# A change to a kernel

A Trainium2 kernel in Tile. Each change is traced through the code before it is run; then its result is given, and at the end why.

## The inputs

From the reference program:

~~~python
D_MODEL = 1024
BATCH = 1
SEQ = 512
DEPTH = 2
CTX_LEN = 256
GRID_W = 64
SGU_HEADS = 4
SGU_HEAD_DIM = 64
SGU_W = SGU_HEADS * SGU_HEAD_DIM
CHUNK = 128
FNET_GROUPS = 4
FNET_GROUP_DIM = 64
FNET_W = FNET_GROUPS * FNET_GROUP_DIM
MLA_HEADS = 4
QK_NOPE_DIM = 128
QK_ROPE_DIM = 64
QK_DIM = QK_NOPE_DIM + QK_ROPE_DIM
V_DIM = 128
Q_LORA = 256
KV_LORA = 128
MLA_W = MLA_HEADS * V_DIM
Q_BLOCK = 128
ROPE_THETA = 10000.0
OFF_U = 0
OFF_V = OFF_U + SGU_W
OFF_F = OFF_V + SGU_W
OFF_Q = OFF_F + FNET_W
OFF_KV = OFF_Q + Q_LORA
OFF_KR = OFF_KV + KV_LORA
IN_W = OFF_KR + QK_ROPE_DIM
MIX_W = SGU_W + FNET_W + MLA_W
N_EXPERTS = 16
EC_FACTOR = 2
D_EXPERT = 512
EPS = 1e-6
kernel_name = "hybrid_dit_sgu_fnet_mla_ecmoe"
_drawn_inputs = setup_inputs
def setup_inputs(seed: int = 0) -> dict:
    key = jax.random.key(seed)
    ks = jax.random.split(key, 22)
    def nrm(k, shape, scale):
        return jax.random.normal(k, shape, jnp.float32) * scale
    return {
        "x": nrm(ks[0], (BATCH, SEQ, D_MODEL), 1.0),
        "c": nrm(ks[1], (BATCH, D_MODEL), 1.0),
        "ctx": nrm(ks[2], (BATCH, CTX_LEN, D_MODEL), 1.0),
        "c_ctx": nrm(ks[3], (D_MODEL,), 1.0),
        "w_ada": nrm(ks[4], (DEPTH, D_MODEL, 6 * D_MODEL), 0.5 * D_MODEL ** -0.5),
        "b_ada": nrm(ks[5], (DEPTH, 6 * D_MODEL), 0.01),
        "w_in": nrm(ks[6], (DEPTH, D_MODEL, IN_W), D_MODEL ** -0.5),
        "sgu_norm": 1.0 + nrm(ks[7], (DEPTH, SGU_W), 0.01),
        "w_sgu": nrm(ks[8], (DEPTH, SGU_HEADS, CHUNK, CHUNK), CHUNK ** -0.5),
        "b_sgu": 1.0 + nrm(ks[9], (DEPTH, SGU_HEADS, CHUNK), 0.01),
        "q_lora_norm": 1.0 + nrm(ks[10], (DEPTH, Q_LORA), 0.01),
        "w_uq": nrm(ks[11], (DEPTH, Q_LORA, MLA_HEADS * QK_DIM), Q_LORA ** -0.5),
        "kv_lora_norm": 1.0 + nrm(ks[12], (DEPTH, KV_LORA), 0.01),
        "w_ukv": nrm(ks[13], (DEPTH, KV_LORA, MLA_HEADS * (QK_NOPE_DIM + V_DIM)), KV_LORA ** -0.5),
        "q_norm": 1.0 + nrm(ks[14], (DEPTH, QK_DIM), 0.01),
        "k_norm": 1.0 + nrm(ks[15], (DEPTH, QK_DIM), 0.01),
        "w_out": nrm(ks[16], (DEPTH, MIX_W, D_MODEL), MIX_W ** -0.5),
        "w_router": nrm(ks[17], (DEPTH, D_MODEL, N_EXPERTS), D_MODEL ** -0.5),
        "w_gate": nrm(ks[18], (DEPTH, N_EXPERTS, D_MODEL, D_EXPERT), D_MODEL ** -0.5),
        "w_up": nrm(ks[19], (DEPTH, N_EXPERTS, D_MODEL, D_EXPERT), D_MODEL ** -0.5),
        "w_down": nrm(ks[20], (DEPTH, N_EXPERTS, D_EXPERT, D_MODEL), D_EXPERT ** -0.5),
    }
def setup_inputs(seed=0):
    import zlib
    import numpy as np
    out = dict(_drawn_inputs(seed))
    spreads = {}
    factors = {'ctx': 4.679,
     'b_ada': 4.495,
     'sgu_norm': 8.0,
     'b_sgu': 8.0,
     'q_lora_norm': 8.0,
     'kv_lora_norm': 8.0,
     'q_norm': 8.0,
     'k_norm': 8.0}
    for name, (base, spread) in spreads.items():
        noise = np.random.default_rng([zlib.crc32(name.encode()), seed]).standard_normal(out[name].shape)
        drawn = base * np.exp(spread * noise) if base else spread * noise
        out[name] = __import__('jax').numpy.asarray(drawn.astype(out[name].dtype))
    for name, factor in factors.items():
        out[name] = (out[name] * factor).astype(out[name].dtype)
    return out
~~~

## The kernel

This version passes the check below. Parts that the changes do not touch are left out, as marked.

~~~python
import math
from contextlib import ExitStack
import numpy as np
import concourse.bass as bass
import concourse.tile as tile
from concourse import mybir
from concourse.masks import make_identity
from concourse._compat import with_exitstack
F32 = mybir.dt.float32
F32R = mybir.dt.float32r
BF16 = mybir.dt.bfloat16
I32 = mybir.dt.int32
U32 = mybir.dt.uint32
AF = mybir.ActivationFunctionType
OP = mybir.AluOpType
AX = mybir.AxisListType
PSUM = bass.MemoryType.PSUM
DRAM = bass.MemoryType.DRAM
EPS = 1e-6
NM = 258
PGW = 8 * NM
NPG = 18
NAW = 2
DEPTH_W = 4
NT4 = 6
NT2 = 7
FG2 = (3, 7)
FH = 1
PG = lambda l, p, a: p
AW = lambda l, p, a: a
A1 = lambda l, p, a: a if l else p
RP = {"W2": PG, "W3": AW, "four": AW, "Wuq": AW, "Wo": PG}
OV1 = 4
RQ = (0, 8, 8, 9)
OV2 = 0
XW = 4
KVS = lambda m, p, r, s, t: (m, p, r, s, t)
FS = 2
FG3 = 1
FX = 0
FQ = 1
FK = 2
@with_exitstack
def tile_hybrid_dit(ctx: ExitStack, tc: tile.TileContext, I: dict, out: bass.AP, mark=lambda s: None):
    nc = tc.nc
    D = 1024
    LT, CT = 4, 2
    NE = 16
    act, dve, pool, pe = nc.scalar, nc.vector, nc.gpsimd, nc.tensor
    cst = ctx.enter_context(tc.tile_pool(name="cst", bufs=1))
    pgp = ctx.enter_context(tc.tile_pool(name="pgp", bufs=NPG))
    wk = ctx.enter_context(tc.tile_pool(name="wk", bufs=2))
    st = ctx.enter_context(tc.tile_pool(name="st", bufs=4))
    ps = ctx.enter_context(tc.tile_pool(name="ps", bufs=1, space=PSUM))
    dr = ctx.enter_context(tc.tile_pool(name="dr", bufs=1, space=DRAM))
    uid = [0]
    def nm(s):
        uid[0] += 1
        return f"{s}{uid[0]}"
    def page(dt=F32):
        return pgp.tile([128, PGW], dt, tag="pg", name=nm("pg"), bufs=NPG)
    def awp(dt=F32):
        return pgp.tile([128, PGW], dt, tag="aw", name=nm("aw"), bufs=NAW)
    def psA():
        return ps.tile([128, 1024], F32, tag="A", name=nm("A"), bufs=2)
    def psB():
        return ps.tile([128, 512], F32, tag="B", name=nm("B"), bufs=4)
    def t4(dt=F32):
        return wk.tile([128, 1024], dt, tag="t4", name=nm("t4"), bufs=NT4)
    def t2(dt=F32):
        return wk.tile([128, 512], dt, tag="t2", name=nm("t2"), bufs=NT2)
    def small(w, dt=F32):
        return st.tile([128, w], dt, tag=f"s{w}", name=nm("s"), bufs=4 if w == 16 else 6)
    def ld(o, i):
        return nc.sync.dma_start(o, i)
    def f(ap):
        return ap.bitcast(F32)
    def copy(o, i, **k):
        act.activation(o, i, AF.Copy, **k)
    def sub(eng, lo, full, hi):
        eng.tensor_tensor(lo, full, f(hi), op=OP.subtract)
    def split(src, hi, lo, eng=None):
        copy(hi, src)
        sub(eng or dve, lo, src, hi)
    lastmm = [None]
    def mm(o, a, b, first, last):
        lastmm[0] = pe.matmul(o, a, b, start=first, stop=last, skip_group_check=True)
        return lastmm[0]
    def mm3(o, a, b, first, last):
        mm(o, a[0], b[0], first, False)
        mm(o, a[0], b[1], False, False)
        mm(o, a[1], b[0], False, last)
    def rms(o, ss, n):
        pool.tensor_scalar(o, ss, 1.0 / n, EPS, op0=OP.mult, op1=OP.add)
        e = mhalf[:, :o.shape[-1]]
        if len(o.shape) == 3:
            e = mhalf[:, :1].unsqueeze(1).to_broadcast(list(o.shape))
        pool.tensor_tensor(o, o, e, op=OP.pow)
    def sumsq(acc, src):
        j = t2(BF16) if src.shape[-1] <= 512 else wk.tile([128, 1024], BF16, tag="t2", name=nm("t2"), bufs=NT2)
        act.activation(j[:, :src.shape[-1]], src, AF.Square, accum_out=acc)
    ident = cst.tile([128, 128], F32, name="ident")
    make_identity(nc, ident)
    mhalf = cst.tile([128, 8], F32, name="mhalf")
    pool.memset(mhalf, -0.5)
    iota = cst.tile([128, 512], F32, name="iota")
    pool.iota(iota, pattern=[[1, 512]], base=0, channel_multiplier=0, allow_small_or_imprecise_dtypes=True)
    hcol = cst.tile([64, 1], F32, name="hcol")
    pool.memset(hcol[0:32], 0.0)
    pool.memset(hcol[32:64], 1.0)
    sel = cst.tile([128, 16], F32, name="sel")
    dve.tensor_tensor(sel, ident[:, 0:16], ident[:, 32:48], op=OP.add)
    dve.tensor_tensor(sel, sel, ident[:, 64:80], op=OP.add)
    dve.tensor_tensor(sel, sel, ident[:, 96:112], op=OP.add)
    ccol = cst.tile([128, 2, 8], F32, name="ccol")
    ld(ccol[:, 0, :], I["c"].rearrange("o (p j) -> p (o j)", j=8))
    ld(ccol[:, 1, :], I["c_ctx"].rearrange("(p j) -> p j", j=8))
    cT = cst.tile([128, 8, 32], F32, tag="k1", name="cT", bufs=1)
    pool.memset(cT, 0.0)
    act.activation(cT[:, :, 0:2].rearrange("p j s -> p s j"), ccol, AF.Silu)
    cols = {}
    rows = {}
    mod1 = {}
    mod2 = {}
    adps = {}
    def ada_load(l, hf, u, w):
        v = I["w_ada"][l].rearrange("(p j) n -> p j n", j=8)[:, 2 * u:2 * u + 2]
        for c in range(2):
            ld(w[:, 0:2048].rearrange("p (j c n) -> p j c n", j=2, c=2)[:, :, c],
               v[:, :, c * 1024 + hf * 512:c * 1024 + (hf + 1) * 512])
        return w
    def ada_half(l, hf, u, w, dep=None):
        if u == 0:
            adps[l, 0, hf] = psB()
        p = adps[l, 0, hf]
        for j in range(2):
            for q in range(4):
                x = mm(p[32 * q:32 * q + 32, 0:256], cT[:, 2 * u + j, :],
                       w[:, j * 1024 + q * 256:j * 1024 + (q + 1) * 256], u + j == 0, u + j == 4)
                if dep and j + q == 0:
                    after(x, dep)
        if u < 3:
            return
        if hf == 0:
            mod1[l] = cst.tile([128, 2, 48], F32, tag="mod1", name=f"mod1_{l}", bufs=2)
            mod2[l] = cst.tile([128, 2, 16], F32, tag="mod2", name=f"mod2_{l}", bufs=2)
        m = mod1[l]
        a = t2()
        copy(a[:, 0:256], p[:, 0:256])
        t = psB()
        for x in range(2):
            pe.transpose(t[:, x * 128:(x + 1) * 128], a[:, x * 128:(x + 1) * 128], ident)
        tv = t[:, 0:256].rearrange("p (b c r w) -> p b c r w", b=2, c=2, r=2)
        def part(v, c):
            return v.rearrange("p (c h r b) -> p c h b r", c=2, h=2, r=2)[:, c, hf]
        for s in range(2):
            for c in range(2):
                dve.tensor_tensor(part(m[:, s, 0:16], c), tv[:, :, c, :, s], part(cols[l][:, 7:23], c), op=OP.add)
        dve.tensor_scalar(m[:, :, 8 + 4 * hf:12 + 4 * hf], m[:, :, 8 + 4 * hf:12 + 4 * hf], 1.0, None, op0=OP.add)
    def ada_unit(l, g, j):
        if j == 0:
            adps[l, g] = psB()
        p = adps[l, g]
        w = awp()
        ld(w[:, 0:2048], I["w_ada"][l].rearrange("(p j) n -> p j n", j=8)[:, j, g * 2048:(g + 1) * 2048])
        for q in range(4):
            mm(p[32 * q:32 * q + 32, :], cT[:, j, :], w[:, q * 512:(q + 1) * 512], j == 0, j == 7)
        if j == 7:
            ada_finish(l, g)
# ... lines 170 to 203 left out
    def gate_b(g, l, which, s):
        for h in range(2):
            p = psB()
            for k in range(4):
                c = 16 + 8 * (which - 1) + 4 * h + k
                pe.transpose(p[:, k * 128:(k + 1) * 128], mod1[l][:, s, c:c + 1].to_broadcast([128, 128]), ident)
            if h:
                dve.tensor_copy(g[:, 512:1024], p)
            else:
                copy(g[:, 0:512], p)
    def gate_half(g, l, s):
        p = psB()
        for q in range(4):
            for k in range(4):
                c = 24 + 4 * (q % 2) + k
                mm(p[32 * q:32 * q + 32, k * 128:(k + 1) * 128], mod1[l][:, s, c:c + 1].to_broadcast([128, 32]),
                   ident, True, True)
        copy(g, p)
        return g
    def after(a, b):
        tc.add_manual_dep(a.ins, b.ins.name, mybir.DependencyInfo(mybir.DependencyClass.Sync,
                                                                  mybir.DependencyReason.DATA), reason="order")
    inflight = []
    def wload(o, i):
        d = ld(o, i)
        if len(inflight) >= DEPTH_W:
            after(d, inflight[-DEPTH_W])
        inflight.append(d)
    queue = []
    def fill(n):
        for _ in range(min(n, len(queue))):
            mark("+ada")
            queue.pop(0)()
            mark("-ada")
# ... lines 238 to 240 left out
    xc_d = dr.tile([256, 1024], F32, name="xc_d")
    xr_d = [dr.tile([512, 1024], F32, name="xr_d"), dr.tile([256, 1024], F32, name="xrc_d")]
    def load_cols(l):
        c = cst.tile([128, 71], F32, tag="colp", name=f"colp{l}", bufs=2)
        ld(c, I["colp"][l])
        cols[l] = c
    def load_rows(l, r, kn):
        def src(o, n):
            return bass.AP(tensor=I["rowp"].tensor, offset=I["rowp"].offset + l * 640 + o, ap=[[0, 128], [1, n]])
        ld(r, src(0, 512))
        ld(kn, src(512, 128))
        rows[l] = r
    def load_w(src, c0, n, scale=None, later=None, rp=page):
        K = src.shape[0] // 128
        kk = max(1, 2048 // n)
        W = []
        v = src.rearrange("(k p) n -> p k n", p=128)
        for i, k0 in enumerate(range(0, K, kk)):
            m = min(kk, K - k0)
            raw, hi, lo = rp(), page(F32R), page(F32R)
            rv = raw[:, 0:m * n].rearrange("p (k n) -> p k n", k=m)
            hm = m if later is None else m // 2
            for j in range(0, m, hm):
                ld(rv[:, j:j + hm], v[:, k0 + j:k0 + j + hm, c0:c0 + n])
            def fin(i=i, k0=k0, m=m, hi=hi, lo=lo, raw=raw, rv=rv):
                if scale is not None:
                    for j in range(m):
                        dve.tensor_scalar(rv[:, j], rv[:, j], scale[:, k0 + j:k0 + j + 1], None, op0=OP.mult)
                copy(hi[:, 0:m * n], raw[:, 0:m * n])
                sub(pool if i % 2 else dve, lo[:, 0:m * n], raw[:, 0:m * n], hi[:, 0:m * n])
            def part(j, eng, m=m, hi=hi, lo=lo, raw=raw):
                c = slice(j * n, (j + m // 2) * n)
                copy(hi[:, c], raw[:, c])
                sub(eng, lo[:, c], raw[:, c], hi[:, c])
# ... lines 275 to 282 left out
    def proj_k(o, H, L, a, W, k, K):
        mm3(o, (H[k][:, a * 128:(a + 1) * 128], L[k][:, a * 128:(a + 1) * 128]), W[k], k == 0, k == K - 1)
    def proj(o, H, L, a, W, fl=()):
        for k in range(len(W)):
            proj_k(o, H, L, a, W, k, len(W))
            if k in fl:
                fill(1)
    def steps(n, *stages):
        S = len(stages)
        def one(i):
            for z in range(S):
                if 0 <= i - z < n:
                    stages[z](i - z)
        return [lambda i=i: one(i) for i in range(n + S - 1)]
    def skew(n, *stages):
        for x in steps(n, *stages):
            x()
    def weave(*chains):
        todo = sorted(((j + 1) / len(c), i, j) for i, c in enumerate(chains) for j in range(len(c)))
        for _, i, j in todo:
            chains[i][j]()
    def rope(tab, src, a, dst, nh):
        cs, sn = tab[:, 0, a], tab[:, 1, a]
        b = t2()
        bv = b[:, 0:64 * nh].rearrange("p (h c z i) -> p h c z i", h=nh, c=2, z=2)
        sv = src.rearrange("p h (c z i) -> p h c z i", c=2, z=2)
        snv = sn.rearrange("p (c z i) -> p c z i", c=2, z=2)
        for z in range(2):
            for c in range(2):
                pool.tensor_tensor(bv[:, :, c, z], sv[:, :, c, 1 - z],
                                   snv[:, c, z].unsqueeze(1).to_broadcast([128, nh, 16]), op=OP.mult)
        dve.tensor_tensor(dst, src, cs.unsqueeze(1).to_broadcast([128, nh, 64]), op=OP.mult)
        dve.tensor_tensor(dst, dst, b[:, 0:64 * nh].rearrange("p (h e) -> p h e", h=nh), op=OP.add)
    def layer(l):
# ... lines 317 to 319 left out
        def tiles(ctx_too):
            return [(0, a) for a in range(LT)] + ([(1, a) for a in range(CT)] if ctx_too else [])
        mark("ln1")
        def ln1_load(s):
            n = CT if s else LT
            src = (c_d if s else x_d) if l == 0 else (xc_d if s else None)
            pgs = [page()[:, 0:2048].rearrange("p (a d) -> p a d", a=2) for _ in range(n // 2)]
            for a in range(n):
                if src is not None:
                    ld(pgs[a // 2][:, a % 2], src[a * 128:(a + 1) * 128, :])
            return pgs
        def ln1(s, pgs):
            n = CT if s else LT
            ss, r = small(4), small(4)
            for a in range(n):
                xa = xi = pgs[a // 2][:, a % 2]
                if l and s == 0:
                    xi = xres[a // 2][:, a % 2]
                sumsq(ss[:, a:a + 1], xi)
                rms(r[:, a:a + 1], ss[:, a:a + 1], D)
                dve.tensor_scalar(xa, xi, r[:, a:a + 1], None, op0=OP.mult)
        w1f = []
        if l == 0:
            load_cols(0)
            xl = ln1_load(0)
            wa = [ada_load(0, 0, u, page()) for u in range(4)]
            W1 = load_w(win, 768, 448, later=w1f)
            wb = [ada_load(0, 1, u, page()) for u in range(4)]
            xcx = ln1_load(1)
            ln1(0, xl)
# ... lines 350 to 360 left out
        HS = {}
        raws = {}
        pgl, pgc = page(), page()
        rope_t = pgc[:, 1024:1536].rearrange("p (c a d) -> p c a d", c=2, a=4)
        krs = pgc[:, 1536:1920].rearrange("p (i e) -> p i e", i=6)
# ... lines 366 to 390 left out
        def ht(s, i):
            mark("ht")
            if s not in HS:
                n = CT if s else LT
                HS[s] = ([], [])
                hl[s] = [page(F32R) for _ in range(n // 2)], [page(F32R) for _ in range(n // 2)]
            ht_step(s, xcx if s else xl, *hl[s], i)
        def g1(s, i):
            mark("ht")
            n = CT if s else LT
            nq = 0 if (last and s) else 256
            if s not in acc:
                if s:
                    acc[s] = [psB()[:, 0:nq + 192] for _ in range(2)]
# ... lines 405 to 411 left out
        def g1_post(s):
            n = CT if s else LT
            nq = 0 if (last and s) else 256
            for a in range(n):
                dst = (pgc if s else pgl)[:, a * 384:(a + 1) * 384]
                src = acc[s][a]
                dve.tensor_copy(dst[:, 256 - nq:384], src[:, 0:nq + 128])
                copy(krs[:, a + 4 * s], src[:, nq + 128:nq + 192])
                raws[s, a] = dst
        def squares(o, src, junk):
            n = src.shape[1]
            jv = junk[:, 0:n * src.shape[2]].rearrange("p (a e) -> p a e", a=n)
            act.activation(jv, src, AF.Square)
            return dve.reduce_sum(o, jv, axis=AX.X)
        def g1_sq(s):
            n = CT if s else LT
            rv3 = (pgc if s else pgl)[:, 0:384 * n].rearrange("p (a e) -> p a e", a=n)
            sl = slice(4 * s, 4 * s + n)
            squares(sskv[:, sl], rv3[:, :, 256:384], t2())
            if not (last and s):
                squares(ssq[:, sl], rv3[:, :, 0:256], t4())
            return squares(sskr[:, sl], krs[:, sl], t2())
        def consts():
            load_rows(l, pgl[:, 1536:2048], pgc[:, 1920:2048])
            ld(rope_t, I["rope"].rearrange("c (a p) d -> p c a d", p=128))
        if l == 0:
            def adb(u):
                mark("+ada")
                ada_half(0, 1, u, wb[u], lastmm[0])
                mark("-ada")
# ... lines 442 to 458 left out
            g1(0, 3)
            W2 = load_w(win, 0, 512, later=w2f, rp=RP["W2"](l, page, awp))
            consts()
            fill(FS)
# ... lines 463 to 468 left out
        else:
            ht(0, 0)
            consts()
            for k in range(8):
                if k < 7:
                    ht(0, k + 1)
                if k == 3:
                    W2 = load_w(win, 0, 512, later=w2f, rp=RP["W2"](l, page, awp))
                g1(0, k)
        rv, sv = small(8), small(8)
        up, vhi, vlo = page(), page(F32R), page(F32R)
        upv = up[:, 0:1536].rearrange("p (i e) -> p i e", i=6)
        vhv = vhi[:, 0:1536].rearrange("p (i e) -> p i e", i=6)
# ... lines 482 to 523 left out
        mark("G2")
        W3 = load_w(win, 512, 256, rp=RP["W3"](l, page, awp))
        g2(1, 1)
        for j in range(2, npair):
            g2(j, 0)
            g2(j, 1)
        mark("G3")
        fhi, flo = page(F32R), page(F32R)
        fhv = fhi[:, 0:1536].rearrange("p (i e) -> p i e", i=6)
        flv = flo[:, 0:1536].rearrange("p (i e) -> p i e", i=6)
# ... lines 534 to 543 left out
        cTp = {}
        kvpg = page(F32R)
        for s in (0, 1):
            n = CT if s else LT
            w = n * 128
            q_too = not (last and s)
            if q_too:
                rms(rq[:, 4 * s:4 * s + n], ssq[:, 4 * s:4 * s + n], 256)
# ... lines 552 to 558 left out
            def tpose(ft, hi, lo):
                t = psB()
                for a in range(n):
                    pe.transpose(t[:, a * 128:(a + 1) * 128], raws[s, a][:, ft * 128:(ft + 1) * 128], ident)
                split(t[:, 0:w], hi, lo)
                cTp[s, ft] = (hi, lo)
            if q_too:
                qpg = page(F32R)
                for ft in range(2):
                    tpose(ft, qpg[:, ft * w:(ft + 1) * w], qpg[:, (2 + ft) * w:(3 + ft) * w])
# ... lines 569 to 581 left out
        def lhs(s, ft, a):
            h_, l_ = cTp[s, ft]
            return h_[:, a * 128:(a + 1) * 128], l_[:, a * 128:(a + 1) * 128]
        yT = {}
        def ypages(s, k0, k1):
            n = CT if s else LT
            w = n * 128
            per = 1024 // w
            for k in range(k0, k1):
                if (k - k0) % per == 0:
                    p = page(F32R)
                o = ((k - k0) % per) * 2 * w
                yT[s, k] = (p[:, o:o + w], p[:, o + w:o + 2 * w])
        mark("sgu")
        ni = 4 if last else 6
        wsr = t2()
        dp = page(F32R)
        wsp = dp[:, 1024:2048]
        ld(wsr.rearrange("q (h p) -> q h p", h=4), I["w_sguT"][l].rearrange("h q p -> q h p"))
        split(wsr, wsp[:, 0:512], wsp[:, 512:1024])
        yav = upv
        def sgu_g(hp):
            mark("sgu")
            for z in range(2):
                t = psB()
                h = 2 * hp + z
                tv = t[:, 0:64 * ni].rearrange("p (i e) -> p i e", i=ni)
                mm3(tv, (wsp[:, h * 128:(h + 1) * 128], wsp[:, 512 + h * 128:512 + (h + 1) * 128]),
                    (vhv[:, 0:ni, h * 64:(h + 1) * 64], vlv[:, 0:ni, h * 64:(h + 1) * 64]), True, True)
                dve.scalar_tensor_tensor(yav[:, 0:ni, h * 64:(h + 1) * 64], tv, cols[l][:, h:h + 1],
                                         upv[:, 0:ni, h * 64:(h + 1) * 64], op0=OP.add, op1=OP.mult)
        def sgu_t(s):
            mark("sgu")
            n = CT if s else LT
            ypages(s, 0, 4)
            for k in range(2):
                t = psB()
                for a in range(n):
                    pe.transpose(t[:, a * 128:(a + 1) * 128], yav[:, 4 * s + a, k * 128:(k + 1) * 128], ident)
                split(t[:, 0:n * 128], *yT[s, k])
        mark("four")
        tr, th, tl = RP["four"](l, page, awp)(), page(F32R), page(F32R)
        ld(tr[:, 0:PGW].rearrange("p (c a m) -> p c a m", c=2, a=4), I["dftn"].rearrange("c (a p) m -> p c a m", p=128))
        copy(th, tr)
# ... lines 626 to 629 left out
        def tab(c, a, s):
            o = (c * 4 + a) * NM
            return [z[:, o:o + NM] if s == 0 else z[:, o:o + 260:2] for z in (th, tl)]
        def four_t1(s, T1, hf):
            mark("four")
            n = CT if s else LT
            m2 = 258 if s == 0 else 130
            d = T1[:, hf * 4 * m2:(hf + 1) * 4 * m2].rearrange("p (z c w) -> p z c w", z=2, c=2)
            for c in range(2):
                t = psB()
                for a in range(n):
                    i = 4 * s + a
                    mm3(t[:, 0:m2], (fhv[:, i, hf * 128:(hf + 1) * 128], flv[:, i, hf * 128:(hf + 1) * 128]),
                        tab(c, a, s), a == 0, a == n - 1)
                split(t[:, 0:m2], d[:, 0, c, 0:m2], d[:, 1, c, 0:m2])
        def four_y(s, T1, hf):
            mark("four")
            n = CT if s else LT
            N = n * 128
# ... lines 649 to 656 left out
            M = N // 2
# ... lines 658 to 663 left out
        for s in streams:
            def mk(s=s):
                T1s[s] = dp[:, 1024:PGW] if s else page(F32R)
                four_t1(s, T1s[s], 0)
            xs_ += [mk, lambda s=s: four_t1(s, T1s[s], 1)]
        for s in streams:
            xs_ += [lambda s=s: four_y(s, T1s[s], 0), lambda s=s: four_y(s, T1s[s], 1)]
        mark("Q")
        Wuq = load_w(I["w_uq"][l], 0, 768, cols[l][:, 4:6], rp=RP["Wuq"](l, page, awp))
        escl = {}
        qt_ = tiles(not last)
        qps, qns, qrs = {}, {}, {}
        ssq2 = st.tile([128, 6, 4], F32, tag="ssq2", name=nm("ssq2"), bufs=1)
        es_all = st.tile([128, 6, 4], F32, tag="es", name=nm("es"), bufs=1)
        lazy = {}
        def lp(key, n=1):
            if key not in lazy:
                lazy[key] = [page(F32R) for _ in range(n)]
            return lazy[key] if n > 1 else lazy[key][0]
        def tviews(s, isk):
            if s == 0:
                P = lp(("L", isk), 3)
# ... lines 686 to 690 left out
            P, CR = lp(("C", isk)), lp("CR")
# ... lines 692 to 695 left out
        def transposed6(src, s, a, isk):
# ... lines 697 to 700 left out
            if s == 0:
                PL = lp(("L", isk), 3)
                d = [PL[z][:, 0:2048].rearrange("p (u w) -> p u w", u=4)[:, :, c] for z in range(2)]
                e = [PL[2][:, z * 1024:(z + 1) * 1024].rearrange("p (u w) -> p u w", u=2)[:, :, c] for z in range(2)]
            else:
                PC, CR = lp(("C", isk)), lp("CR")
# ... lines 707 to 711 left out
        def q_mm(i):
            mark("Q")
            s, a = qt_[i]
            t = psA()
            for k in range(2):
                for h in range(2):
                    mm3(t[:, h * 512:h * 512 + 384], lhs(s, k, a),
                        (Wuq[k][0][:, h * 384:(h + 1) * 384], Wuq[k][1][:, h * 384:(h + 1) * 384]), k == 0, k == 1)
            qps[i] = t
# ... lines 721 to 735 left out
        def q_rope(i):
            s, a = qt_[i]
            if s == 0:
                rope(rope_t, qrs[i][:, 0:256].rearrange("p (h e) -> p h e", h=4), a,
                     qns[i][:, 512:768].rearrange("p (h e) -> p h e", h=4), 4)
        def q_t(i):
            s, a = qt_[i]
            transposed6(qns[i], s, a, 0)
        qs_ = steps(len(qt_), q_mm, q_post, q_rope, q_t)
        def addfill(c, n):
            return [lambda x=x: (x(), fill(n)) for x in c]
        QT, KT = {}, {}
        def q_end():
            nqt = len(qt_)
            rms(es_all[:, 0:nqt], ssq2[:, 0:nqt], 192)
            pool.tensor_scalar(es_all[:, 0:nqt], es_all[:, 0:nqt], 192.0 ** -0.5, 0.0, op0=OP.mult, op1=OP.add)
            for s in streams:
                QT[s] = tviews(s, 0)
        mark("kv")
        Vp = {}
        def kv_setup():
            wkr = t4()
            wkp = lp("wk")
            ld(wkr, I["w_ukv"][l])
            dve.tensor_scalar(wkr, wkr, cols[l][:, 6:7], None, op0=OP.mult)
            split(wkr, wkp[:, 0:1024], wkp[:, 1024:2048])
        ssk = st.tile([128, 6, 4], F32, tag="ssk", name=nm("ssk"), bufs=1)
        rk = st.tile([128, 6, 4], F32, tag="rk", name=nm("rk"), bufs=1)
# ... lines 764 to 766 left out
        def kv_mm(i):
            mark("kv")
            s, a = kt_[i]
            t = psA()
            wkp = lp("wk")
            for h in range(2):
                mm3(t[:, h * 512:(h + 1) * 512], lhs(s, 2, a),
                    (wkp[:, h * 512:(h + 1) * 512], wkp[:, 1024 + h * 512:1536 + h * 512]), True, True)
            kps[i] = t
        def kv_post(i):
            s, a = kt_[i]
            if i % 2 == 0:
                vpg[i // 2] = page(F32R)
            tv = kps[i].rearrange("p (h e) -> p h e", h=4)
            o = (i % 2) * 1024
# ... lines 782 to 797 left out
        def kv_rms(i):
            dve.tensor_scalar(ssk[:, i], ssk[:, i], sskr[:, i:i + 1], None, op0=OP.add)
            rms(rk[:, i], ssk[:, i], 192)
        def kv_sc(i):
            k = kns[i]
            k4 = k[:, 0:512].rearrange("p (h e) -> p h e", h=4)
            dve.tensor_tensor(k4, k4, rk[:, i].unsqueeze(2).to_broadcast([128, 4, 128]), op=OP.mult)
            pool.tensor_tensor(k[:, 512:768].rearrange("p (h e) -> p h e", h=4),
                               krs[:, i].unsqueeze(1).to_broadcast([128, 4, 64]),
                               rk[:, i].unsqueeze(2).to_broadcast([128, 4, 64]), op=OP.mult)
        def kv_t(i):
            s, a = kt_[i]
            transposed6(kns[i], s, a, 1)
        def kv_end():
            for s in (0, 1):
                KT[s] = tviews(s, 1)
# ... lines 814 to 817 left out
        def att_s(n):
            mark("att")
            s, h, a = units[n]
            for b in (0, 1):
                if b not in KT:
                    KT[b] = tviews(b, 1)
            t = psA()
            parts = [(t[:, 0:256], 1)] if s else [(t[:, 0:512], 0), (t[:, 512:768], 1)]
            for first, u, b in ((True, h, 0), (False, 4 + h // 2, 64 * (h % 2))):
                rr = slice(b, b + 64) if u >= 4 else slice(0, 128)
                for j, (qa, kb) in enumerate(((0, 0), (0, 1), (1, 0))):
                    for po, pi in parts:
                        mm(po, QT[s][u][qa][rr, a * 128:(a + 1) * 128], KT[pi][u][kb][rr, :],
                           first and j == 0, (not first) and j == 2)
            aS[n] = t
        def att_p(n):
            s, h, a = units[n]
            t = aS[n]
            W = 256 if s else 768
# ... lines 837 to 840 left out
            P = t4()
# ... lines 842 to 845 left out
        def att_t(n):
            s, h, a = units[n]
            nk = 2 if s else 6
            if a == 0:
                aT[s, h] = [awp(F32R) if j < 2 else page(F32R) for j in range(nk // 2)]
            for b in range(0, nk, 4):
                m = min(4, nk - b)
# ... lines 853 to 859 left out
        def att_v(n):
            s, h, a = units[n]
            N = CT if s else LT
# ... lines 863 to 869 left out
            for j in range(nk):
                v = aT[s, h][j // 2][:, 0:2048].rearrange("p (j z w) -> p j z w", j=2, z=2)
                V = Vp[j + 4 * s]
# ... lines 873 to 901 left out
        mark("wo")
        Wo = [load_w(I["w_out"][l], 512 * h, 512, rp=RP["Wo"](l, page, awp)) for h in range(2)]
        wr = t2()[:, 0:256].rearrange("p (k e) -> p k e", k=8)
        pool.memset(wr, 0.0)
        ld(wr[:, :, 0:16], I["w_router"][l].rearrange("(k p) e -> p k e", p=128))
        def modT(s, t, dst, w):
            m = mod2[l]
            for k in (0, 4, 1, 5, 2, 6, 3, 7):
                i = t[k // 4][:, (k % 4) * w:(k % 4 + 1) * w]
                if k < 4:
                    act.activation(dst(k), i, AF.Identity, scale=m[:, s, 8 + k:9 + k], bias=m[:, s, k:k + 1])
                else:
                    dve.tensor_scalar(dst(k), i, m[:, s, 8 + k:9 + k], m[:, s, k:k + 1], op0=OP.mult, op1=OP.add)
        WT = {}
        g1p = page()
        g2p = g1p if last else page()
        gate_b(g1p[:, 0:1024], l, 1, 0)
        if not last:
            gate_b(g1p[:, 1024:2048], l, 1, 1)
            gate_half(g2p[:, 0:512], l, 1)
        gb, gh = g2p[:, 1024:2048], g2p[:, 0:512]
        gate_b(gb, l, 2, 0)
        def wout_stages(s):
# ... lines 925 to 927 left out
            C = WT[s] = dict(ss=small(8), r=small(4))
# ... lines 929 to 933 left out
            else:
                wrs = cst.tile([128, 8, 32], F32, tag="k1", name=f"wrs{l}", bufs=1)
            bB = cst.tile([128, 16], F32, tag=f"bB{s}", name=nm("bB"), bufs=1)
# ... lines 937 to 942 left out
            C["rt"] = [st.tile([128, 64], F32, tag="rt", name=nm("rt"), bufs=4) for _ in range(2 if s else 4)]
            if l == 0 and s == 0:
                for z in range(2):
                    xres[z] = page()[:, 0:2048].rearrange("p (a d) -> p a d", a=2)
                for a in range(LT):
                    ld(xres[a // 2][:, a % 2], src[a * 128:(a + 1) * 128, :])
            if s:
                xc = page()[:, 0:2048].rearrange("p (a d) -> p a d", a=2)
                for a in range(n):
                    ld(xc[:, a], src[a * 128:(a + 1) * 128, :])
            for a in range(n):
                C["x", a] = xc[:, a] if s else xres[a // 2][:, a % 2]
            def w_mm(a, h, ks=range(8)):
                if 0 in ks:
                    C["t", a, h] = psA()[:, 0:512]
                for k in ks:
                    proj_k(C["t", a, h], ys[0], ys[1], a, Wo[h], k, 8)
            def w_add(a, h):
                xt, t = C["x", a], C["t", a, h]
                hs = slice(h * 512, (h + 1) * 512)
                u = t2()
                dve.tensor_tensor(u, t, g[:, hs], op=OP.mult)
                dve.tensor_tensor(xt[:, hs], xt[:, hs], u, op=OP.add)
                act.activation(t2()[:, 0:512], xt[:, hs], AF.Square, scale=1.0 / 32,
                               accum_out=C["ss"][:, 2 * a + h:2 * a + h + 1])
            def w_post(a):
                w_add(a, 1)
                xt = C["x", a]
                if s:
                    act.dma_start(xc_d[a * 128:(a + 1) * 128, :], xt)
                u = t4()
                ss, r = C["ss"][:, 2 * a:2 * a + 2], C["r"][:, a:a + 1]
                pool.tensor_scalar(r, ss[:, 0:1], ss[:, 1:2], EPS, op0=OP.add, op1=OP.add)
                pool.tensor_tensor(r, r, mhalf[:, 0:1], op=OP.pow)
                dve.tensor_scalar(u, xt, r, None, op0=OP.mult)
                pool.dma_start(xr_d[s][a * 128:(a + 1) * 128, :], u)
            def w_t(a, h):
                t = psB()
                for j in range(4):
                    pe.transpose(t[:, j * 128:(j + 1) * 128], C["x", a][:, (4 * h + j) * 128:(4 * h + j + 1) * 128], ident)
                hT = C["h", a] = t2()
                copy(hT, t)
            def w_l(a, h):
                for j in range(4):
                    z = mm(C["lg"][32 * j:32 * j + 32, a * 128:(a + 1) * 128], wrs[:, 4 * h + j, :],
                           C["h", a][:, j * 128:(j + 1) * 128], a == 0 and h == 0, h == 1)
                    if a == 0 and h == 0:
                        C["first", j] = z
                    elif h == 0:
                        after(z, C["first", j])
                if h:
                    C["lgs", a] = t2()[:, 0:128]
                    copy(C["lgs", a], C["lg"][:, a * 128:(a + 1) * 128])
            def w_s(a):
                t = C["rt", a] = psB()
                mm(t[:, 0:16], C["lgs", a], sel, True, True)
                mx, sm, z = small(1), small(1), small(16)
                C["af", a] = z
                dve.scalar_tensor_tensor(z, t[:, 0:16], C["r"][:, a:a + 1], bB, op0=OP.mult, op1=OP.add)
                dve.reduce_max(mx, z, axis=AX.X)
                dve.tensor_scalar(mx, mx, -1.0, None, op0=OP.mult)
                act.activation(z, z, AF.Exp, bias=mx, accum_out=sm)
                dve.reciprocal(sm, sm)
                dve.tensor_scalar(z, z, sm, None, op0=OP.mult)
            def w_f(a):
                t = C["rt", a]
                pe.transpose(t[0:16, 128:256], C["af", a], ident)
                dve.tensor_copy(C["aff"][0:16, a * 128:(a + 1) * 128], t[0:16, 128:256])
            return [dict(a=a, s=s, m=w_mm, add=w_add, post=w_post, t=w_t, l=w_l, s_=w_s, f=w_f) for a in range(n)]
        R = {}
        def top(s, c0, w, cap, q0=0, q1=9):
            aff = WT[s]["aff"]
            b2 = WT[s]["b2"][0:16]
            aa = [aff[0:16, c0:c0 + w], b2[:, 0:w]]
            vals, xf = (z[0:16, 0:cap] for z in WT[s]["rt"][2 * (c0 > 0):2 * (c0 > 0) + 2])
            ix = b2[:, 256:256 + cap].bitcast(U32)
            for q in range(q0, min(q1, cap // 8)):
                v8 = vals[:, 8 * q:8 * q + 8]
                dve.max(v8, aa[q % 2])
                if q < cap // 8 - 1:
                    dve.match_replace(aa[(q + 1) % 2], v8, aa[q % 2], -1.0)
                dve.max_index(ix[:, 8 * q:8 * q + 8], v8, aa[q % 2])
            if q1 < cap // 8:
                return
            if c0:
                dve.tensor_scalar(xf, ix, float(c0), None, op0=OP.add)
            else:
                dve.tensor_copy(xf, ix)
            return vals, xf
        def router_a(s, *q):
            R[s] = top(s, 0, 256, 32 if s else 64, *q)
        def lab(x):
            mark("wout%d" % x["s"])
        def w_head(T):
            for i, x in enumerate(T):
                lab(x)
                x["m"](x["a"], 0)
                x["add"](x["a"], 0)
                if i:
                    y = T[i - 1]
                    y["t"](y["a"], 0)
                    y["l"](y["a"], 0)
        def w_tail(T, done):
            y = z = None
            for i, x in enumerate(T):
                lab(x)
                a = x["a"]
                x["m"](a, 1, range(0, 3))
                if z:
                    z["f"](z["a"])
                    done(z)
                    lab(x)
                if i == 0:
                    T[-1]["t"](T[-1]["a"], 0)
                if y:
                    y["t"](y["a"], 1)
                x["m"](a, 1, range(3, 5))
                if i == 0:
                    T[-1]["l"](T[-1]["a"], 0)
                if y:
                    y["l"](y["a"], 1)
                x["m"](a, 1, range(5, 7))
                if y:
                    y["s_"](y["a"])
                x["m"](a, 1, range(7, 8))
                x["post"](a)
                z, y = y, x
            y["t"](y["a"], 1)
            z["f"](z["a"])
            done(z)
            y["l"](y["a"], 1)
            y["s_"](y["a"])
            y["f"](y["a"])
            done(y)
        def done(x):
            s, a = x["s"], x["a"]
            if s:
                if a == 1:
                    router_a(1)
                    router_b(1)
                    prep(1, 0)
                    loads_gu(0)
                    loads_d(0)
                    loads_gu(1)
            elif a:
                router_a(0, RQ[a - 1], RQ[a])
        def router_m(s):
            va, xa = R[s]
            vb, xb = top(s, 256, 256, 64)
            rv, rx = vb[:, ::-1], xb[:, ::-1]
            m = t2()[0:16]
            mk, dx = m[:, 0:64], m[:, 64:128]
            dve.tensor_tensor(dx, xa, rx, op=OP.subtract)
            dve.tensor_tensor(mk, va, rv, op=OP.is_ge)
            dve.tensor_tensor(dx, dx, mk, op=OP.mult)
            dve.tensor_tensor(xa, dx, rx, op=OP.add)
            dve.tensor_tensor(va, va, rv, op=OP.max)
        def router_b(s):
            va, xa = R[s]
            cap = 32 if s else 64
            tk = t2()[0:16]
            t = psB()
            gc = cst.tile([128, 16], F32, tag=f"gc{s}", name=nm("gc"), bufs=1)
            ig = cst.tile([64, 16], I32, tag=f"ig{s}", name=nm("ig"), bufs=1)
            sc = ig
            def spread(i, src):
                v = tk[:, i * 128:(i + 1) * 128]
                dve.tensor_copy(v.rearrange("p (q c) -> p q c", c=cap),
                                src.unsqueeze(1).to_broadcast([16, 128 // cap, cap]))
                pe.transpose(t[:, 16 * i:16 * i + 16], v, ident[0:16, 0:16])
            spread(1, xa)
            dve.tensor_copy(ig, t[0:64, 16:32])
            if s:
                sc = cst.tile([64, 16], I32, tag="isc", name=nm("isc"), bufs=1)
                dve.tensor_scalar(sc, t[0:64, 16:32], 2.0, hcol, op0=OP.mult, op1=OP.add)
            spread(0, va)
            for o in (0, 16):
                dve.tensor_copy(gc[0:64, o // 2:o // 2 + 8], t[0:64, o:o + 16:2])
                dve.tensor_copy(gc[64:128, o // 2:o // 2 + 8], t[64:128, o + 1:o + 16:2])
            R[s] = (gc, ig, sc)
        Wt = {}
        M = {}
        def wpages(names, p, kt):
            kk = kt // 2
            n = 2048 // kk
            for z in range(2):
                for name, i in ((name, i) for name in names for i in range(2)):
                    g = awp() if (kt == 4 and z == 1) else page()
                    wload(g[:, 0:2048], I[name][l, 2 * p + i].rearrange("(p k) n -> p (k n)", k=kt)
                          [:, z * 2048:(z + 1) * 2048])
                    for k in range(kk):
                        Wt[name, p, i, z * kk + k] = g[:, k * n:(k + 1) * n]
        def loads_gu(p):
            if p < 8:
                mark("moe")
                wpages(("w_gate", "w_up"), p, 8)
        def loads_d(p):
            if p < 8:
                mark("moe")
                wpages(("w_down",), p, 4)
        xc2 = xc_d.rearrange("n (h d) -> (n h) d", h=2)
        def prep(s, p):
            ig = R[s][1]
            xg = t4()
            if s == 0:
                for i in range(2):
                    e = 2 * p + i
                    pool.indirect_dma_start(out=xg[64 * i:64 * i + 64], out_offset=None, in_=xr_d[0],
                                            in_offset=bass.IndirectOffsetOnAxis(ap=ig[:, e:e + 1], axis=0))
            else:
                for i in range(4):
                    e = 2 * p + i
                    pool.indirect_dma_start(out=xg[32 * i:32 * i + 32], out_offset=None, in_=xr_d[1],
                                            in_offset=bass.IndirectOffsetOnAxis(ap=ig[0:32, e:e + 1], axis=0))
            M["xg", s, p] = xg
        def prep_t(s, p):
            xg = M["xg", s, p]
            t = [psB(), psB()]
            for k in (0, 4, 1, 5, 2, 6, 3, 7):
                pe.transpose(t[k // 4][:, (k % 4) * 128:(k % 4 + 1) * 128], xg[:, k::8], ident)
            xs = t4()
            modT(s, t, lambda k: xs[:, k * 128:(k + 1) * 128], 128)
            M["xs", s, p] = xs
            if s:
                M["xs", s, p + 1] = xs
        def gu(s, p):
            xs = M["xs", s, p]
            if s == 0:
                t = psA()
                for z, name in enumerate(("w_gate", "w_up")):
                    for k in range(8):
                        for i in range(2):
                            mm(t[64 * i:64 * i + 64, z * 512:(z + 1) * 512],
                               xs[:, k * 128 + 64 * i:k * 128 + 64 * i + 64], Wt[name, p, i, k], k == 0, k == 7)
                hd = t2()
                act.activation(hd, t[:, 0:512], AF.Silu)
                dve.tensor_tensor(hd, hd, t[:, 512:1024], op=OP.mult)
            else:
                t = psB()
                for k in range(8):
                    for q in range(4):
                        i = q % 2
                        b = k * 128 + 64 * (p % 2) + 32 * i
                        mm(t[32 * q:32 * q + 32], xs[:, b:b + 32], Wt["w_up" if q >= 2 else "w_gate", p, i, k],
                           k == 0, k == 7)
                hd = t2()
                act.activation(hd[64:128], t[0:64], AF.Silu)
                dve.tensor_tensor(hd[64:128], hd[64:128], t[64:128], op=OP.mult)
            M["hd", s, p] = hd
        def th_(s, p):
            hd = M["hd", s, p]
            t = psB()
            r = slice(64, 128) if s else slice(0, 128)
            w = 64 if s else 128
            for k in range(4):
                pe.transpose(t[:, k * w:(k + 1) * w], hd[r, k::4], ident[r, r])
            hT = t2()
            copy(hT[:, 0:4 * w], t[:, 0:4 * w])
            M["hT", s, p] = hT
        def dn(s, p):
            hT = M["hT", s, p]
            gc, ig, sc = R[s]
            t = psB() if s else psA()
            if s == 0:
                for k in range(4):
                    for h in range(2):
                        for i in range(2):
                            mm(t[64 * i:64 * i + 64, h * 512:(h + 1) * 512],
                               hT[:, k * 128 + 64 * i:k * 128 + 64 * i + 64],
                               Wt["w_down", p, i, k][:, h * 512:(h + 1) * 512], k == 0, k == 3)
                yh, yl = t4(F32R), t4(F32R)
                for h in range(2):
                    hs = slice(h * 512, (h + 1) * 512)
                    dve.scalar_tensor_tensor(t[:, hs], t[:, hs], gc[:, p:p + 1], gb[:, hs], op0=OP.mult, op1=OP.mult)
                copy(yh, t)
                sub(dve, yl, t, yh)
                oh = t2(F32R)
                dve.tensor_scalar(oh, iota, gc[:, 8 + p:9 + p], None, op0=OP.is_equal)
                M["y", p] = (yh, yl, oh)
                return
            for k in range(4):
                for q in range(4):
                    i, h = q // 2, q % 2
                    mm(t[32 * q:32 * q + 32, 0:512], hT[:, k * 64 + 32 * i:k * 64 + 32 * i + 32],
                       Wt["w_down", p, i, k][:, h * 512:(h + 1) * 512], k == 0, k == 3)
            y = t2()
            dve.scalar_tensor_tensor(y, t[:, 0:512], gc[:, p:p + 1], gh, op0=OP.mult, op1=OP.mult)
            for i in range(2):
                e = 2 * p + i
                pool.indirect_dma_start(out=xc2, out_offset=bass.IndirectOffsetOnAxis(ap=sc[:, e:e + 1], axis=0),
                                        in_=y[64 * i:64 * i + 64], in_offset=None, compute_op=OP.add)
        def scat(p):
            yh, yl, oh = M["y", p]
            for a in range(LT):
                xa = xres[a // 2][:, a % 2]
                for h in range(2):
                    hs = slice(h * 512, (h + 1) * 512)
                    t = psB()
                    o1 = oh[:, a * 128:(a + 1) * 128]
                    mm(t, o1, yh[:, hs], True, False)
                    mm(t, o1, yl[:, hs], False, True)
                    dve.tensor_tensor(xa[:, hs], xa[:, hs], t, op=OP.add)
                if last and p == 7:
                    ld(out_d[a * 128:(a + 1) * 128, :], xa)
        if not last:
            T = wout_stages(1) + wout_stages(0)
            w_head(T)
            w_tail(T, done)
            prep_t(1, 0)
            mark("wout0")
            router_m(0)
            mark("moe")
            gu(1, 0)
            th_(1, 0)
            dn(1, 0)
            mark("wout0")
            router_b(0)
        else:
            mark("wout0")
            T = wout_stages(0)
            w_head(T)
            w_tail(T, done)
            loads_gu(0)
            loads_gu(1)
            mark("wout0")
            router_m(0)
            router_b(0)
        mark("moe")
        if last:
            loads_d(0)
            prep(0, 0)
            prep(0, 1)
            prep_t(0, 0)
            gu(0, 0)
            for p in range(8):
                loads_gu(p + 2)
                loads_d(p + 1)
                if p + 1 < 8:
                    prep_t(0, p + 1)
                if p + 2 < 8:
                    prep(0, p + 2)
                if p + 1 < 8:
                    gu(0, p + 1)
                th_(0, p)
                dn(0, p)
                if p:
                    scat(p - 1)
            scat(7)
        else:
            prep(0, 0)
            prep(0, 1)
            prep_t(0, 0)
            gu(0, 0)
            for p in range(8):
                loads_gu(p + 2)
                loads_d(p + 1)
                if p + 1 < 8:
                    prep_t(0, p + 1)
                if p + 2 < 8:
                    prep(0, p + 2)
                if p % 2 == 0 and p + 2 < 8:
                    prep(1, p + 2)
                if p + 1 < 8:
                    gu(0, p + 1)
                th_(0, p)
                dn(0, p)
                if p % 2 == 1 and p + 1 < 8:
                    prep_t(1, p + 1)
                if p + 1 < 8:
                    gu(1, p + 1)
                if p:
                    th_(1, p)
                    dn(1, p)
                if p:
                    scat(p - 1)
            scat(7)
    for l in range(2):
        if l:
            for hf in range(2):
                for u in range(4):
                    queue.append(lambda hf=hf, u=u: ada_half(1, hf, u, ada_load(1, hf, u, awp())))
        for g in (1, 2):
            for j in range(8):
                queue.append(lambda l=l, g=g, j=j: ada_unit(l, g, j))
    layer(0)
    layer(1)
    mark(f"free {tile.free_sbuf_bytes_per_partition(tc)}")
def _consts():
    n = np.arange(512)
    f32 = np.float32
    half = 16
    freqs = f32(10000.0) ** (-np.arange(half, dtype=f32) / f32(half))
    rope = np.zeros((2, 512, 64), f32)
    for c, pos in enumerate((n // 64, n % 64)):
        ang = (pos.astype(f32)[:, None] * freqs.astype(f32)).astype(f32).astype(np.float64)
        rope[0, :, c * 32:c * 32 + 16] = np.cos(ang)
        rope[0, :, c * 32 + 16:c * 32 + 32] = np.cos(ang)
        rope[1, :, c * 32:c * 32 + 16] = -np.sin(ang)
        rope[1, :, c * 32 + 16:c * 32 + 32] = np.sin(ang)
    m = np.arange(NM)
    a = 2 * np.pi * ((n[:, None] * m[None]) % 512) / 512
    dftn = np.stack([np.cos(a), np.sin(a)]).astype(f32)
    k = np.arange(64)
    b = 2 * np.pi * ((k[:, None] * k[None]) % 64) / 64
    dftd = np.zeros((4, 128, 128), f32)
    for s, ntok in enumerate((512, 256)):
        for c, fn in enumerate((np.cos, np.sin)):
            v = fn(b) / math.sqrt(64 * ntok)
            dftd[2 * s + c, :64, :64] = v
            dftd[2 * s + c, 64:, 64:] = v
    return {"rope": rope, "dftn": dftn, "dftd": dftd}
def _arrays(inputs):
    a = {k: np.asarray(v) for k, v in inputs.items()}
    o = {n: a[n] for n in ("x", "c", "ctx", "c_ctx", "w_ada", "w_in", "w_uq", "w_ukv", "w_out",
                           "w_router", "w_gate", "w_up", "w_down")}
    o["w_sguT"] = np.ascontiguousarray(a["w_sgu"].transpose(0, 1, 3, 2))
    cp = []
    for l in range(2):
        cp.append(np.concatenate([a["b_sgu"][l].T, a["q_lora_norm"][l].reshape(2, 128).T,
                                  a["kv_lora_norm"][l].reshape(1, 128).T, a["b_ada"][l].reshape(48, 128).T,
                                  a["b_ada"][l, 3072:4096].reshape(128, 8),
                                  a["b_ada"][l, 4096:5120].reshape(128, 8)], axis=1))
    o["colp"] = np.ascontiguousarray(np.stack(cp))
    o["rowp"] = np.ascontiguousarray(np.concatenate([a["sgu_norm"], a["q_norm"], a["k_norm"][:, 128:],
                                                         a["k_norm"][:, :128]], axis=1))
    o.update(_consts())
    return {k: np.ascontiguousarray(v) for k, v in o.items()}
_OUTS = [((1, 512, 1024), "float32")]
def kernel(**inputs):
    import concourse.bacc as _bacc
    import concourse.tile as _tile
    from concourse.bass_utils import run_bass_kernel_spmd as _run
    nc = _bacc.Bacc("TRN2", target_bir_lowering=False, num_devices=1)
    arrays, args = {}, {}
    for name, a in _arrays(inputs).items():
        arrays[f"in_{name}_dram"] = a
        args[name] = nc.dram_tensor(f"in_{name}_dram", a.shape, mybir.dt.from_np(a.dtype), kind="ExternalInput").ap()
    shape, dtype = _OUTS[0]
    o = nc.dram_tensor("out_0_dram", shape, mybir.dt.from_np(np.dtype(dtype)), kind="ExternalOutput").ap()
    with _tile.TileContext(nc) as tc:
        tile_hybrid_dit(tc, args, o)
    r = _run(nc, [arrays], core_ids=[0])
    return r.results[0]["out_0_dram"]
~~~

## The check

Each version is built for the chip and then run in the instruction-level simulator with its race detector on. The run must end, and the outputs must be finite and agree with the reference within bounds. A version can fail by a data race, a semaphore race, a deadlock, NaN or inf, wrong values, a read of memory that it has not written, or a refusal by the build. The simulator fills memory that was never written with NaN and refuses most reads of bytes that still belong to an earlier tile. Tile gives a tile its slot at its first write; tiles of one tag take their slots in the order in which the code first writes them, while other ready work may be reordered; a deadlock over slots is found when the kernel is built.

## Change 1, to the kernel above

~~~diff
--- before.py
+++ after.py
@@ -40,6 +40,9 @@
 FX = 0
 FQ = 1
 FK = 2
+AW0 = 2
+AW1 = 2
+LG1 = 0
 @with_exitstack
 def tile_hybrid_dit(ctx: ExitStack, tc: tile.TileContext, I: dict, out: bass.AP, mark=lambda s: None):
     nc = tc.nc
@@ -1081,7 +1084,7 @@
                     router_a(1)
                     router_b(1)
                     prep(1, 0)
-                    loads_gu(0)
+                    loads_gu(0, AW0)
                     loads_d(0)
                     loads_gu(1)
             elif a:
@@ -1122,20 +1125,21 @@
             R[s] = (gc, ig, sc)
         Wt = {}
         M = {}
-        def wpages(names, p, kt):
+        def wpages(names, p, kt, aw=0):
             kk = kt // 2
             n = 2048 // kk
             for z in range(2):
                 for name, i in ((name, i) for name in names for i in range(2)):
-                    g = awp() if (kt == 4 and z == 1) else page()
+                    g = awp() if (kt == 4 and z == 1) or aw > 0 else page()
+                    aw -= 1
                     wload(g[:, 0:2048], I[name][l, 2 * p + i].rearrange("(p k) n -> p (k n)", k=kt)
                           [:, z * 2048:(z + 1) * 2048])
                     for k in range(kk):
                         Wt[name, p, i, z * kk + k] = g[:, k * n:(k + 1) * n]
-        def loads_gu(p):
+        def loads_gu(p, aw=0):
             if p < 8:
                 mark("moe")
-                wpages(("w_gate", "w_up"), p, 8)
+                wpages(("w_gate", "w_up"), p, 8, aw)
         def loads_d(p):
             if p < 8:
                 mark("moe")
@@ -1261,9 +1265,13 @@
             mark("wout0")
             T = wout_stages(0)
             w_head(T)
+            if LG1:
+                loads_gu(0, AW1)
+                loads_gu(1)
             w_tail(T, done)
-            loads_gu(0)
-            loads_gu(1)
+            if not LG1:
+                loads_gu(0, AW1)
+                loads_gu(1)
             mark("wout0")
             router_m(0)
             router_b(0)
~~~

### Trace

1. Hunks in order.
 - Constants: `AW0 = 2`, `AW1 = 2`, `LG1 = 0`.
 - `done`, the s = 1, a = 1 branch (layer 0 only): `loads_gu(0)` becomes `loads_gu(0, AW0)`. It touches tags "pg" and "aw".
 - `wpages` gains `aw=0`. The page choice becomes `awp() if (kt == 4 and z == 1) or aw > 0 else page()`, followed by `aw -= 1`.
 - `loads_gu` gains `aw` and passes it on. `loads_d` is unchanged.
 - Last layer: `LG1` picks the place of `loads_gu(0, AW1); loads_gu(1)`. With 0 the place stays after `w_tail`, and only the tag of two tiles changes.

2. Which tiles move? `wpages(("w_gate", "w_up"), 0, 8, 2)` runs z = 0 in the order (w_gate,0), (w_gate,1), (w_up,0), (w_up,1). The precedence reads as `((kt == 4 and z == 1) or aw > 0)`. Trip 1: aw = 2, `awp()`. Trip 2: aw = 1, `awp()`. Trip 3: aw = 0, `page()`. The last trip, z = 1 with (w_up,1), has aw = -5, `page()`. So `Wt["w_gate", 0, 0, 0..3]` and `Wt["w_gate", 0, 1, 0..3]` live in "aw". That tag has `NAW = 2` slots, so both are taken.

3. Shape and names: `awp()` gives [128, PGW] with PGW = 8 * 258 = 2064 fp32, and `g[:, 0:2048]` fits. With kk = 4 and n = 512, k = 3 ends at column 2048. Every `Wt` key is still written by one DMA before its readers. No slot is added to any tag, so space does not grow. The DMA is fp32 to fp32 from the sync queue, which is legal for an SBUF destination.

4. Which "aw" tiles come next in layer 0? `loads_d(0)` follows at once: `wpages(("w_down",), 0, 4)`, with kk = 2 and n = 1024. z = 0 takes two `page()` tiles holding k = 0, 1. z = 1 takes two `awp()` tiles holding k = 2, 3 of i = 0 and i = 1. Each needs a slot that a w_gate tile holds.

5. When do the w_gate tiles release? A release depends on all accessors. Readers of `Wt["w_gate", 0, i, 0..3]` are `gu(1, 0)`, by `Wt["w_up" if q >= 2 else "w_gate", p, i, k]`, and `gu(0, 0)`, by `Wt[name, p, i, k]`. Both read i = 0 and i = 1. So neither slot returns before the `gu(0, 0)` matmuls have run.

6. Who needs w_down k = 2, 3 first? In the `not last` branch the code order is `prep_t(1, 0)`, `router_m(0)`, `gu(1, 0)`, `th_(1, 0)`, `dn(1, 0)`, `router_b(0)`, then `prep(0, 0)`, `prep(0, 1)`, `prep_t(0, 0)`, `gu(0, 0)`. `dn(1, 0)` runs k = 0..3 with `Wt["w_down", p, i, k]`. Its k = 0 and 1 matmuls read "pg" tiles and can run; k = 2 reads an "aw" tile. Thus `dn(1, 0)` waits for a load that waits for `gu(0, 0)`, which the code places later.

7. Can the scheduler lift `gu(0, 0)` above the stalled part of `dn(1, 0)`? Ready work may be reordered, and the PSUM tile of `dn(1, 0)` is first written by the k = 0 matmul, so tag "B" order alone does not block it: the tag has 4 slots, and the later `psB()` tiles could be first written after that matmul. The question moves to what `gu(0, 0)` itself needs.

8. `gu(0, 0)` reads `M["xs", 0, 0]`, written in `prep_t(0, 0)` from `xg`. `xg` comes from `prep(0, 0)`, whose gather reads `ig[:, e:e + 1]` with `ig = R[0][1]`. `R[0]` gets that `ig` in `router_b(0)`, after `dn(1, 0)`. There `spread(1, xa)` copies into `tk = t2()[0:16]`, transposes it, and `dve.tensor_copy(ig, t[0:64, 16:32])` follows. So `ig` needs the first write of `tk`, a tile of tag "t2".

9. Tag "t2" is first written in code order. The "t2" tile just before `tk` is `y = t2()` in `dn(1, 0)`. It is first written by `dve.scalar_tensor_tensor(y, t[:, 0:512], gc[:, p:p + 1], gh, ...)`, which reads all of the accumulated columns and needs the k = 3 matmuls. The 7 slots of "t2" do not help: the order of first writes holds even with slots free.

10. The cycle in full: the w_down z = 1 load needs an "aw" slot → `gu(0, 0)` done → `xs` and `xg` → `ig` → `tk` first written → `y` first written → `dn(1, 0)` k = 2, 3 → the w_down z = 1 load. Does any edge drop out? The slot edge would drop if only one w_gate tile were in "aw", since even then the second w_down tile could follow only after the first is released; with 2 of 2 slots taken, the first w_down tile already has no slot. Before the change the w_gate tiles were "pg" pages and the two "aw" slots could serve w_down as soon as the attention and weight users were done, so this edge is new.

11. Correction to step 10: its aside about one tile is not needed for the verdict. `AW0 = 2` fills the tag, and every edge stands on a printed line.

12. Last layer: `loads_gu(0, AW1)`, `loads_gu(1)`, then `loads_d(0)`. Its z = 1 tiles also wait for `gu(0, 0)`, but there `router_b(0)`, `prep(0, 0)`, `prep_t(0, 0)` and `gu(0, 0)` all precede the first reader, `dn(0, 0)`. `loads_gu(2)` and `loads_d(1)` come after `gu(0, 0)`. No cycle arises there.

13. Data hazards: Tile makes the semaphores, and the new slot reuse is covered by tile releases. No race or stale read is visible. The left-out lines of `att_t` only use "aw" earlier, and neither they nor those of `wout_stages` can free the w_gate tiles.

14. Weighing: one fault was found, in layer 0, and it does not depend on timing. It is a circular wait through two "aw" slots, closed by the first-write order of "t2". The forecast is that the build finds a deadlock over slots before any value is computed.

Verdict before the run: it deadlocks (chance of passing: 5 in 100).

### Result

The version deadlocked.

~~~text
DeadlockException: Deadlock detected!
Tile aw681_3692 (needed by I-3693, InstDMACopy from kernel.py::78) is waiting for a slot of tag 'aw' of pool 'pgp' (bufs=2); all of that tag's slots are held by aw671_3672, aw672_3674.
If the tiles on a line above must be live at the same time, raise bufs= for their tag or give some of them another tag.
  line 1390, in kernel: with _tile.TileContext(nc) as tc:
~~~

## Trying a fix

Step 10 found this: aw671 and aw672 are the two w_gate tiles, six pages and two w_down pages follow, and aw681 is the first z = 1 w_down tile. The repair must leave w_down slots free of `gu(0, 0)`; only NAW - AW0 of those tiles may use "aw".

~~~diff
--- before.py
+++ after.py
@@ -1086,5 +1086,5 @@
                     prep(1, 0)
                     loads_gu(0, AW0)
-                    loads_d(0)
+                    loads_d(0, NAW - AW0)
                     loads_gu(1)
             elif a:
@@ -1126,10 +1126,10 @@
         Wt = {}
         M = {}
-        def wpages(names, p, kt, aw=0):
+        def wpages(names, p, kt, aw=0, nd=NAW):
             kk = kt // 2
             n = 2048 // kk
             for z in range(2):
                 for name, i in ((name, i) for name in names for i in range(2)):
-                    g = awp() if (kt == 4 and z == 1) or aw > 0 else page()
+                    g = awp() if (kt == 4 and z == 1 and i < nd) or aw > 0 else page()
                     aw -= 1
                     wload(g[:, 0:2048], I[name][l, 2 * p + i].rearrange("(p k) n -> p (k n)", k=kt)
@@ -1141,8 +1141,8 @@
                 mark("moe")
                 wpages(("w_gate", "w_up"), p, 8, aw)
-        def loads_d(p):
+        def loads_d(p, nd=NAW):
             if p < 8:
                 mark("moe")
-                wpages(("w_down",), p, 4)
+                wpages(("w_down",), p, 4, 0, nd)
         xc2 = xc_d.rearrange("n (h d) -> (n h) d", h=2)
         def prep(s, p):
~~~

All four first w_down tiles of layer 0 become pages, so `dn(1, 0)` no longer waits for `gu(0, 0)`. Pages for pair 0 stay at 10: six plus four, where the passing kernel had eight plus two. The w_gate tiles keep both "aw" slots, and `loads_d(1)` follows `gu(0, 0)`. The last layer is untouched. The remaining risk is the changed page order and a second slot cycle hidden behind the first; both look small. Chance of passing: 90 in 100.

The patched version passed the check.

The run confirms that the cycle is gone with `AW0 = 2` and `AW1 = 2` kept; the patched version was not run on a chip. The patch cures the fault for the check. It gives up "aw" for the two z = 1 `w_down` tiles of pair 0 in layer 0, so the move saves no page for that pair. The limit `i < nd` was run there with `nd` at 0, so `AW0 = 1` is not proven.

## Why change 1 failed

Tiles of one tag are first written in code order, as the check text states, and a slot returns only after its tile's last reader. So work that those last readers need must not depend on a later tile of the same tag that can only take one of their slots.

Before the change the layer 0 gate tiles were pages. Both "aw" slots were left for `w_down`, and no tile that `dn(1, 0)` reads had to wait for `gu(0, 0)`.

On a chip. The build stops while the instructions are being ordered, so no program exists and nothing reaches a chip.

The trace in hindsight. The forecast of a deadlock was right, by the right cause. Steps 5 to 10 decided it, above all step 9's "t2" order.

Step 10 is false in "The slot edge would drop if only one w_gate tile were in "aw"". With one, the i = 1 `w_down` tile would still wait for it or for the i = 0 `w_down` tile, and `dn(1, 0)` reads i = 1 at q = 2 and 3, so the edge stays. Step 11 sets the aside apart without correcting it.

Step 13 leans partly on left-out lines for earlier "aw" users. The tile names settle who holds the slots. The patched version keeps `AW1 = 2`, which bears out step 12: the last layer has no slot cycle.

To carry over. When loads move into a small shared tag, list the next tiles of that tag and check, for each of them that finds no free slot, that the holders' last readers do not depend on work that needs it, counting the code order of first writes in other tags such as "t2".
